# A change to a kernel

A Trainium2 kernel in raw Bass. Each change is traced through the code before it is run; then its result is given, and at the end why.

## The inputs

From the reference program:

~~~python
D_MODEL = 1024
BATCH = 1
SEQ = 512
DEPTH = 2
DEC_BATCH = 8
DEC_SEQ = 16
PAST_LEN = 256
CHUNK = 64
N_A_LAYERS = DEPTH // 2
N_B_LAYERS = DEPTH - N_A_LAYERS
MLSTM_INNER = 2 * D_MODEL
MLSTM_HEADS = 4
MLSTM_HEAD_DIM = MLSTM_INNER // MLSTM_HEADS
QKV_BLOCK = 4
CONV_WIDTH = 4
MLA_HEADS = 8
QK_NOPE_DIM = 128
QK_ROPE_DIM = 64
V_HEAD_DIM = 128
KV_LORA_RANK = 256
Q_LORA_RANK = 384
MLA_GATE_WIDTH = MLA_HEADS * V_HEAD_DIM
MLA_SCALE = 1.0 / math.sqrt(QK_NOPE_DIM + QK_ROPE_DIM)
ROPE_BASE = 10000.0
Q_BLOCK = 128
EPS = 1e-6
kernel_name = "yoco_mlstm_mla_stream_step"
~~~

The reference program's inputs, by name, type and shape:

~~~text
x_prompt: float32 [1, 512, 1024]
x_sample: float32 [8, 16, 1024]
state_mlstm_C: float32 [1, 8, 4, 512, 512]
state_mlstm_n: float32 [1, 8, 4, 512]
state_mlstm_m: float32 [1, 8, 4]
state_mlstm_conv: float32 [1, 8, 3, 2048]
cache_mla_ckv: float32 [8, 256, 256]
cache_mla_kpe: float32 [8, 256, 64]
a_norm_w: float32 [1, 1024]
a_w_in: float32 [1, 1024, 4096]
a_conv_w: float32 [1, 4, 2048]
a_conv_b: float32 [1, 2048]
a_w_q: float32 [1, 512, 4, 4]
a_w_k: float32 [1, 512, 4, 4]
a_w_v: float32 [1, 512, 4, 4]
a_w_gates: float32 [1, 6144, 8]
a_b_gates: float32 [1, 8]
a_outnorm_w: float32 [1, 2048]
a_skip: float32 [1, 2048]
a_w_out: float32 [1, 2048, 1024]
kv_norm_w: float32 [1024]
kv_w_dkv: float32 [1024, 320]
kv_latent_norm_w: float32 [256]
kv_w_uk: float32 [256, 8, 128]
kv_w_uv: float32 [256, 8, 128]
b_norm_w: float32 [1, 1024]
b_w_in: float32 [1, 1024, 1408]
b_q_norm_w: float32 [1, 384]
b_w_uq: float32 [1, 384, 1536]
b_w_out: float32 [1, 1024, 1024]
final_norm_w: float32 [1024]
~~~

## The kernel

This version passes the check below. Parts that the changes do not touch are left out, as marked.

~~~python
import math
from contextlib import ExitStack
import concourse.bass as bass
from concourse import mybir
F32 = mybir.dt.float32
BF16 = mybir.dt.bfloat16
ACT = mybir.ActivationFunctionType
ALU = mybir.AluOpType
AX_X = mybir.AxisListType.X
P = 128
SEQ, STREAMS, STEP, PAST = 512, 8, 16, 256
T = SEQ + STREAMS * STEP
# ... lines 13 to 16 left out
KD = D // P
INNER = 2 * D
NI = INNER // P
HEADS, HD = 4, 512
KH = HD // P
TAPS = 4
# ... lines 23 to 30 left out
AH = 8
PAIRS = AH // 2
# ... lines 33 to 38 left out
SLOTS = 4
CS = 4
STEPS = 2 * KH
V_CONV = 0
# ... lines 43 to 57 left out
ARENA = 36976
# ... lines 59 to 66 left out
        self.sem, self.step, self.base, self.k, self.j, self.per = sem, step, 0, 0, None, 0
# ... lines 68 to 74 left out
    def tally(self, sem, step=1):
# ... lines 76 to 79 left out
    def up(self, sem, step=1):
        self.tally(sem, step).k += 1
        return step
    def skip(self, sem, n=1, step=1):
        self.tally(sem, step).k += n
    def all(self, sem, ahead=0, step=1):
        t = self.tally(sem, step)
        v = t.value(ahead)
        return v if t.j is not None or v > 0 else None
    def next(self, sem, step=1):
        v = self.all(sem, 1, step)
        self.skip(sem, 1, step)
        return v
# ... lines 93 to 106 left out
def program(nc, i, o):
    with ExitStack() as ctx:
# ... lines 109 to 116 left out
        work = [pb("work_a", 1024), pb("work_b", 1024)]
# ... lines 118 to 128 left out
        def two(ap):
            return ap.rearrange("p (a b) -> p a b", a=2)
# ... lines 131 to 135 left out
        eps_t = sb("eps_t", [P, 1])
        ring = sb("ring", [P, SLOTS, KD, P])
        rstd = sb("rstd", [P, T])
# ... lines 139 to 145 left out
        arena = sb("arena", [P, ARENA])
        wq_rep = xc[:, NI - 1, 0:NI * 16].rearrange("p (a b c) -> p a b c", b=4, c=4)
        wqk = xc[:, NI - 1, NI * 16:2 * NI * 16].rearrange("p (a b c) -> p a b c", b=4, c=4)
        top, area = [0], [arena[:, :]]
        def shaped(view, dims):
            names = "abcde"[:len(dims)]
            return view if len(dims) == 1 else view.rearrange(f"p ({' '.join(names)}) -> p {' '.join(names)}",
                                                              **dict(zip(names, dims)))
# ... lines 154 to 157 left out
        def take(*dims):
            return shaped(cut(math.prod(dims)), dims)
# ... lines 160 to 171 left out
        Dd.fill, Dd.free = C.fill, C.free
        E = Buffers("E", (0, 1), (0, 1), range(4), range(4))
        F = Buffers("F", (0, 1), (0, 1), (), ())
        O = Buffers("O", (0, 1), (0, 1), (), ())
# ... lines 176 to 195 left out
        w_in = [sem(f"weights_in{n}") for n in range(SLOTS)]
# ... lines 197 to 199 left out
        out_w_in = sem("out_weights_in")
# ... lines 201 to 204 left out
        top[0] = c_at
# ... lines 206 to 208 left out
        top[0] = c_at
# ... lines 210 to 212 left out
        top[0] = 0
        w_mix.append(take(4, KH, P))
        top[0] = 0
# ... lines 216 to 232 left out
        top[0] = c_at
        ct = [take(4, HD) for _ in range(CS)]
        top[0] = 0
# ... lines 236 to 262 left out
        top[0] = c_at - 3688
# ... lines 264 to 288 left out
        gate_rows, b_row, a2 = arena[:, 0:HALF], rstd[:], msel
        top[0] = c_at + 4 * KH * HALF
        a_row, lf, t_row = (take(T) for _ in range(3))
        em_row, wu_row = lf, t_row
        assert top[0] <= c_at + 4 * KH * HALF + 4 * KH * P and c_at + 4 * HD * 2 <= c_at + 4 * KH * HALF
        top[0] = 0
        x1 = take(KD, T)
        xb = take(KD, T)
        gate = take(KD, T)
        og = gate
        ckv = take(RT, T)
        kpe = take(T)
# ... lines 301 to 306 stand in the diff
        kv_tok = take(LAT)
        root_at = top[0]
        lrstd, qrstd = take(T), take(T)
        pexp = [take(SEQ) for _ in range(2)]
        keys_c = take(KEYS_W)
        gate_w_mix = [take(KH, P) for _ in range(2)]
        gate_u4 = take(HALF)
        k0 = top[0]
        xk = take(KD, T)
        top[0] = k0
        osT = take(RT, AH, STREAMS, STEP)
        q0 = top[0]
        csq = take(QT, T)
        top[0] = q0
        qs = take(3, STREAMS, AH, STEP)
        assert top[0] == k0 + KD * T
        spare = [osT.rearrange("p a b c d -> p (a b c d)"), lsq.rearrange("p a b -> p (a b)")]
# ... lines 324 to 329 stand in the diff
        def c_block(at, n):
            return shaped(arena_flat[:, at:at + KD * n], (KD, n))
        XB_AT, LAT_AT, PE_AT = KD * T, 3 * KD * T, 3 * KD * T + (RT + 1 + QT + 2) * T + RT * AH * P
# ... lines 333 to 338 left out
        top[0] = 0
# ... lines 340 to 343 left out
        qn = [take(T) for _ in range(2)]
        kn = [take(SEQ) for _ in range(2)]
        vp = take(NP, 2 * P)
        ptm = [take(NP, SEQ) for _ in range(2)]
        qpe = take(T)
        top[0] = 0
        out_w = take(KD - SLOTS, KD, P)
        out_sum = take(SEQ)
        out_sq = [take(SEQ) for _ in range(2)]
        fnorm = take(D)
# ... lines 354 to 360 stand in the diff
        qb = [take(3, P) for _ in range(2)]
        pts = [take(3, P) for _ in range(2)]
        pexp_f = [take(OWN) for _ in range(2)]
# ... lines 364 to 367 left out
        def own_frames(b):
            return slice(SEQ + b * STEP, SEQ + (b + 1) * STEP)
        PROD_A, MIXED_A = 5 * (NI - 2), 4 * (NI - 2) + 2
        FIRST, SECOND, FOURTH, SIXTH, FIFTH = range(1, 6)
        OUT_PAIRS = KD // 2
        out_tile_order = [0, 1] + [n for m in range(1, OUT_PAIRS) for n in (2 * m + 1, 2 * m)]
        GATE_MM, GATE_OUT, GATE_KEPT = 7, 5, 2
        KEPT_E, MIXED_E = NI - 2 + OUT_PAIRS - 1, MIXED_A + 4 * (OUT_PAIRS - 1)
        X_MIXED = MIXED_E + 4
# ... lines 377 to 403 left out
            return [NP, *range(NP)]
        def turn_bank(h, n):
            return (later_turns if h else first_turns)[n]
# ... lines 407 to 413 stand in the diff
            return slice(32 * (n ^ 1), 32 * (n ^ 1) + 32)
        def own_tiles(ap):
            return ap.rearrange("p (b t) -> p b t", t=STEP)
# ... lines 417 to 419 left out
        def _(sp):
# ... lines 421 to 424 left out
            def first_weights(s):
                sp.dma_start(ring[:, s], i["stream"][s]).then_inc(w_in[s], c.up(w_in[s], 16))
# ... lines 427 to 440 left out
            def load_weight(n, s, user):
                if user is not None:
                    sp.wait_ge(user, c.next(user))
                sp.dma_start(ring[:, s], i["stream"][n]).then_inc(w_in[s], c.up(w_in[s], 16))
            def chunks(dram, h, part):
                return dram[h * KH:(h + 1) * KH, :, part].rearrange("c p n -> p c n")
            def load_k(h):
# ... lines 448 to 451 left out
                sp.dma_start(kc, chunks(k_dram, h, slice(0, T))).then_inc(hk_in, 16)
# ... lines 453 to 606 left out
        def _(pe):
            c = Counts(pe)
            mm = nc.tensor.matmul
            def tokens(buf, lhs, rhs, first, last):
                for a in range(2):
                    done = mm(halves(buf)[:, a, :], lhs, rhs[:, a * HALF:(a + 1) * HALF], start=first, stop=last)
# ... lines 613 to 715 left out
            def product(q, weights, tokens_of, fresh, raised):
                for k in range(KH):
                    last = mm(quarter[q], weights[:, k, :], tokens_of[:, k, :], start=fresh and k == 0, stop=k == KH - 1,
                              skip_group_check=True)
                last.then_inc(raised, c.up(raised))
            upper, lower = slice(0, KH), slice(KH, KD)
# ... lines 722 to 742 left out
            def last_products(n, s):
                pe.wait_ge(prod_kept, c.next(prod_kept))
                product(0, ring[:, 2 * s, lower, :], xh[:, lower, 0:HALF], False, prod_mm)
                pe.wait_ge(prod_sum, c.all(prod_sum, ahead=1))
                product(1, w_mix[s][:, 3], xh[:, lower, HALF:T], True, A.fill[0])
                c.skip(A.free[0])
# ... lines 749 to 931 left out
            def new_n(h, q):
                at = S_NS + q * STREAMS
                mm(small[:, at:at + STREAMS], kh[:, q, NP, :], wb[:, h, :], start=True, stop=True,
                   skip_group_check=True)
                last = mm(small[:, S_NP + q:S_NP + q + 1], kwsum[:, q, :], ones_f[:, 0:1], start=True, stop=True,
                          skip_group_check=True)
# ... lines 938 to 1005 left out
            def out_pair(m):
# ... lines 1007 to 1011 left out
                pe.wait_ge(w_in[0], c.next(w_in[0], step=16))
# ... lines 1013 to 1018 left out
                pe.wait_ge(w_in[1], c.next(w_in[1], step=16))
                out_block(bank[0], ring[:, 1], xc[:, KD:NI, 0:HALF], prod_mm)
                if first:
                    pe.wait_ge(y_mixed, 4)
                pe.wait_ge(w_in[3], c.next(w_in[3], step=16))
                c.skip(w_in[2], 1, 16)
                out_block(bank[1], ring[:, 3], y_mix[3], prod_mm)
                pe.wait_ge(pool_mixed, c.all(pool_mixed, ahead=3))
                out_block(bank[2], o_mix[1], y_mix[1], prod_mm)
                pe.wait_ge(pool_mixed, c.all(pool_mixed, ahead=4))
# ... lines 1029 to 1039 left out
            pe.wait_ge(prod_kept, c.all(prod_kept))
            pe.wait_ge(w_in[0], c.next(w_in[0], step=16))
# ... lines 1042 to 1053 left out
            def weights(slot):
                pe.wait_ge(w_in[slot], c.next(w_in[slot], step=16))
# ... lines 1056 to 1079 left out
            pe.wait_ge(rotated, c.next(rotated))
# ... lines 1081 to 1083 left out
            def sample_scores(b):
# ... lines 1085 to 1089 left out
                for r in range(3):
                    last = mm(bank[s][:, 0:OWN], qb[s][:, r, :], parts[:, r, :], start=r == 0, stop=r == 2)
                last.then_inc(E.bfill[s], c.up(E.bfill[s]))
                c.skip(E.bfree[s])
# ... lines 1094 to 1116 stand in the diff
                              start=k == 0, stop=k == KD - 1)
# ... lines 1118 to 1123 stand in the diff
                if p:
                    pe.wait_ge(gate_out, GATE_OUT * p)
                project(E, 1, lambda k: uq[:, 1, k, :], cq, QT)
                project(E, 0, lambda k: uq[:, 2, k, :], cq, QT)
                for a in range(2):
                    w = 1 - a
                    pe.wait_ge(E.free[w], c.all(E.free[w]))
                    for r in range(RT):
                        last = mm(work[w][:, 0:SEQ], uk[:, a, r, :], ckv[:, r, 0:SEQ], start=r == 0, stop=r == RT - 1)
# ... lines 1133 to 1148 left out
                def scores(t):
                    n = (t + 1) * P
                    if t == 0:
                        pe.wait_ge(rotated, c.next(rotated))
                        if p == 0:
                            pe.wait_ge(tok_ready, c.next(tok_ready))
                    for a in range(2):
                        if (due := c.all(E.bfree[a])) is not None:
                            pe.wait_ge(E.bfree[a], due)
# ... lines 1158 to 1164 left out
                def turn(t):
                    for a in range(2):
                        b = 2 + a
                        pe.wait_ge(prob_ready, c.next(prob_ready))
                        if (due := c.all(E.bfree[b])) is not None:
                            pe.wait_ge(E.bfree[b], due)
# ... lines 1171 to 1183 left out
                def gate_products():
                    s0, s1 = 2 * p % SLOTS, (2 * p + 1) % SLOTS
                    left, right = slice(0, HALF), slice(HALF, T)
                    low, high = quarter[2], quarter[3]
                    out, kept, mixed = GATE_OUT * p, KEPT_E + GATE_KEPT * p, X_MIXED + 4 * p
                    def product(dst, weights, tokens_of, fresh):
                        for k in range(KH):
                            last = mm(dst, weights[:, k, :], tokens_of[:, k, :], start=fresh and k == 0, stop=k == KH - 1,
                                      skip_group_check=True)
                            if k == KH - 1:
                                last.then_inc(gate_mm, 1)
                            yield
                    pe.wait_ge(w_in[s0], c.next(w_in[s0], step=16))
                    pe.wait_ge(E.free[1], c.all(E.free[1]))
                    yield from product(low, ring[:, s0, upper, :], xb[:, upper, left], True)
                    pe.wait_ge(pool_mixed, mixed + 2)
                    yield from product(high, gate_w_mix[1], gate_x_mix[1], True)
                    pe.wait_ge(prod_kept, kept + 1)
                    yield from product(low, ring[:, s0, lower, :], xb[:, lower, left], False)
                    pe.wait_ge(gate_out, out + 1)
                    yield from product(high, gate_w_mix[0], gate_x_mix[0], True)
                    pe.wait_ge(pool_mixed, mixed + 4)
                    pe.wait_ge(prod_kept, kept + 2)
                    yield from product(low, gate_w_mix[3], xb[:, lower, right], True)
                    pe.wait_ge(gate_out, out + 2)
                    yield from product(high, gate_w_mix[2], gate_x_mix[2], True)
                    pe.wait_ge(gate_out, out + 4)
                    pe.wait_ge(w_in[s1], c.next(w_in[s1], step=16))
# ... lines 1212 to 1248 left out
            def sample_outputs(b):
                s = b % 2
                pe.wait_ge(E.bfree[2 + s], c.all(E.bfree[2 + s]))
                if (due := c.all(F.free[s])) is not None:
                    pe.wait_ge(F.free[s], due)
                else:
                    pe.wait_ge(E.free[0], c.all(E.free[0]))
                for r in range(RT):
                    for q in range(3):
                        lhs = keys_by_token(b, 2 * q + r) if q < 2 else kv_tok[:, r * P:(r + 1) * P]
                        at = s * SEQ + r * P
                        last = mm(work[0][:, at:at + P], lhs, pts[s][:, q, :], start=q == 0, stop=q == 2)
                last.then_inc(F.fill[s], c.up(F.fill[s]))
# ... lines 1262 to 1275 stand in the diff
            for h in range(AH):
                for r in range(RT):
                    at = (h % 4) * P
                    last = mm(bank[h // 4][:, at:at + P], uv[:, r, h * P:(h + 1) * P],
# ... lines 1280 to 1285 left out
            for g, (out, tiles) in enumerate(sample_parts):
                for n, t in enumerate(tiles):
                    mm(out[:, n * P:(n + 1) * P], x1[:, t, SEQ:T], ident[:], start=n == 0, stop=False, skip_group_check=True)
            for g, (out, tiles) in enumerate(sample_parts):
                for k in range(KD):
                    if g == 0 and k == 4:
                        pe.wait_ge(E.bfree[1], c.all(E.bfree[1], ahead=1))
                    wide = (ring[:, :, k, :], out_w[:, 0:2, k, :], out_w[:, 2:4, k, :])[g]
# ... lines 1294 to 1300 stand in the diff
        @block.scalar
        def _(act):
            c = Counts(act)
            def inverse_rms(buf, width):
                op = nc.scalar.activation(two(rstd[:]), halves(buf), ACT.Sqrt, bias=eps_t[:], scale=1.0 / width)
# ... lines 1306 to 1317 left out
            def weigh(dst, src, scale, parts):
# ... lines 1319 to 1324 left out
                nc.scalar.activation(dst, src, ACT.Copy, scale=scale).then_inc(part_ready, c.up(part_ready))
# ... lines 1326 to 1330 left out
            def stage_a(n):
                s, last_x = n % 2, n == NI - 1
                if (due := c.all(tail_kept, ahead=-1)) is not None:
                    act.wait_ge(tail_kept, due)
                nc.scalar.activation(x_streams(s, 0, HIST), hist[:, n], ACT.Copy).then_inc(act_own, c.up(act_own))
# ... lines 1336 to 1339 left out
                w0 = vec[:, n * TAPS + V_CONV:n * TAPS + V_CONV + 1]
# ... lines 1341 to 1351 left out
                if n and not last_x:
                    act.wait_ge(prod_mm, c.next(prod_mm))
                    nc.scalar.activation(p1_kept, quarter[0], ACT.Copy).then_inc(prod_kept, c.up(prod_kept))
                    c.skip(prod_mm, 4)
                head, i = divmod(n, KH)
                def weigh_values(outs):
                    if i == 0 and head and outs[0] == 0:
                        act.wait_ge(v_turned, (TT + 1) * head)
                    for out in outs:
# ... lines 1361 to 1365 left out
                        for a in range(2):
# ... lines 1367 to 1370 left out
                            nc.scalar.activation(v_part[a], x, ACT.Copy, scale=w).then_inc(v_mixed, c.up(v_mixed))
# ... lines 1372 to 1451 left out
            def weights(h):
# ... lines 1453 to 1553 left out
            def query(n):
# ... lines 1555 to 1559 left out
                nc.scalar.activation(csq[:, n, :], cq[:, n, :], ACT.Square).then_inc(squares, c.up(squares))
# ... lines 1561 to 1583 left out
            nc.scalar.activation(kv_tok, bank[0][:, 0:LAT], ACT.Copy).then_inc(tok_ready, c.up(tok_ready))
# ... lines 1585 to 1589 left out
            def stage_e(p):
                for w, dst in ((0, pe_raw), (1, qn[0]), (0, qn[1])):
                    act.wait_ge(E.fill[w], c.next(E.fill[w]))
                    nc.scalar.activation(two(dst), halves(work[w]), ACT.Copy).then_inc(E.free[w], c.up(E.free[w]))
                if p:
                    act.wait_ge(gate_out, GATE_OUT * p)
                    act.wait_ge(prod_kept, KEPT_E + GATE_KEPT * p)
# ... lines 1597 to 1599 left out
                def keep_gate(n):
                    if p == PAIRS - 1:
                        return
                    act.wait_ge(gate_mm, GATE_MM * p + (3 if n else 1))
                    if n == 0 and p:
                        act.wait_ge(gate_out, GATE_OUT * p)
                    dst = gate[:, 2 * p + 2, 0:HALF] if n else gate_p1
                    nc.scalar.activation(dst, quarter[2], ACT.Copy).then_inc(prod_kept, 1)
# ... lines 1608 to 1630 left out
            def sample_queries(b):
                if b == 0:
                    act.wait_ge(E.free[1], 3 * PAIRS)
                op = nc.scalar.activation(qb[b % 2], qs[:, :, b].rearrange("p a h t -> p a (h t)"), ACT.Copy)
                op.then_inc(qb_ready, c.up(qb_ready))
            def sample_turned(b):
                s = b % 2
                if (due := c.all(F.fill[s])) is not None:
                    act.wait_ge(F.fill[s], due)
                act.wait_ge(E.bfill[2 + s], c.next(E.bfill[2 + s]))
# ... lines 1641 to 1648 stand in the diff
                nc.scalar.activation(dst, x1[:, t, 0:SEQ], ACT.Square).then_inc(out_squared, c.up(out_squared))
            for p in range(PAIRS):
                stage_e(p)
            exponentials(E, 0, pexp_f[0], OWN)
            for b in range(STREAMS):
                if b + 1 < STREAMS:
                    exponentials(E, (b + 1) % 2, pexp_f[(b + 1) % 2], OWN)
                if b + 2 < STREAMS:
# ... lines 1657 to 1664 stand in the diff
            act.wait_ge(H.fill[0], c.next(H.fill[0]))
            op = nc.scalar.activation(rstd[:, 0:SEQ], work[1][:, 0:SEQ], ACT.Sqrt, bias=eps_t[:], scale=1.0 / D)
            op.then_inc(out_root, c.up(out_root))
            for g, (out, _) in enumerate(sample_parts):
# ... lines 1669 to 1674 left out
            nc.scalar.activation(row_root, row_sum, ACT.Sqrt, bias=eps_t[:], scale=1.0 / D).then_inc(sample_norm, 1)
            act.wait_ge(sample_norm, ROOT_INVERTED)
            act.wait_ge(sample_weighed, 3)
            nc.scalar.activation(y_sample[:, SEQ:D], y_sample[:, SEQ:D], ACT.Copy, scale=row_inv).then_inc(ys_out1, 1)
        @block.vector
        def _(dve):
# ... lines 1681 to 1686 left out
            def scale_norm(out, src, w_col, inv, k, done):
                v.scalar_tensor_tensor(out[:, k, :], src[:, k, :], vec[:, w_col + k:w_col + k + 1], inv,
                                                  ALU.mult, ALU.mult).then_inc(done, c.up(done))
# ... lines 1690 to 1692 left out
            def add_square(k, done=None):
                op = v.tensor_tensor(sq[:, 0, :], sq[:, 0, :], sq[:, k, :], ALU.add)
                op.then_inc(done or dve_own, 1 if done else c.up(dve_own))
# ... lines 1696 to 1717 left out
            def slot_free(s):
                if (due := c.all(tail_kept, ahead=-1)) is not None:
                    dve.wait_ge(tail_kept, due)
            def stored(s):
                if (due := c.all(z_out[s], step=16)) is not None:
                    dve.wait_ge(z_out[s], due)
# ... lines 1724 to 1766 left out
            def mixed_x():
                dve.wait_ge(basis_x_ready, c.all(basis_x_ready))
                left, right = slice(0, HALF), slice(HALF, T)
# ... lines 1770 to 1774 left out
            def values(n, outs):
# ... lines 1776 to 1778 left out
                for out in outs:
                    for a in range(2):
# ... lines 1781 to 1783 left out
                        part = v_acc[:, out, a * HALF:(a + 1) * HALF]
# ... lines 1785 to 1844 left out
            for a in range(2):
                part, raised = slice(a * HALF, (a + 1) * HALF), gates_read if a else dve_own
# ... lines 1847 to 1849 left out
            for a in range(2):
                part, raised = slice(a * HALF, (a + 1) * HALF), gates_read if a else dve_own
# ... lines 1852 to 2051 left out
            left, right = slice(0, HALF), slice(HALF, T)
# ... lines 2053 to 2076 left out
            def both(ap):
# ... lines 2078 to 2149 left out
            def stage_e(p):
# ... lines 2151 to 2153 left out
                dve.wait_ge(rotated, c.all(rotated))
# ... lines 2155 to 2161 left out
                for a in range(2):
                    w = 1 - a
                    dve.wait_ge(E.fill[w], c.next(E.fill[w]))
                    v.tensor_copy(kn[a], work[w][:, 0:SEQ]).then_inc(E.free[w], c.up(E.free[w]))
# ... lines 2166 to 2181 left out
                def add_gate(done, out, part, u):
                    dve.wait_ge(gate_mm, GATE_MM * p + done)
                    v.tensor_tensor(out, part, u, ALU.add).then_inc(gate_out, 1)
                def gate_sums(t):
                    if t == 0:
                        dve.wait_ge(prod_kept, KEPT_E + GATE_KEPT * p + 1)
                        add_gate(2, gate_u2, quarter[3], gate_p1)
                    if t == 2:
                        dve.wait_ge(gate_out, GATE_OUT * p + 1)
                        add_gate(4, gate_u4, quarter[3], gate_u2)
                    if t == 3:
                        dve.wait_ge(gate_out, GATE_OUT * p + 2)
# ... lines 2194 to 2206 left out
                if p == PAIRS - 1:
# ... lines 2208 to 2210 left out
                if p < PAIRS - 1:
                    last_gate_sum()
            for p in range(PAIRS):
                stage_e(p)
            def add_out(t):
                w = t % 2
                dve.wait_ge(O.fill[w], c.next(O.fill[w]))
# ... lines 2218 to 2223 stand in the diff
                op = v.tensor_copy(osT[:, :, :, b, :],
                                   work[0][:, s * SEQ:s * SEQ + LAT].rearrange("p (a h t) -> p a h t", a=RT, t=STEP))
                op.then_inc(F.free[s], c.up(F.free[s]))
            dve.wait_ge(gate_mm, GATE_MM * (PAIRS - 1))
            for s in range(2):
                v.memset(own_pad[s], 0.0).then_inc(dve_own, c.up(dve_own))
            dve.wait_ge(dve_own, c.all(dve_own))
            own_probabilities(0)
# ... lines 2232 to 2243 stand in the diff
                op = v.tensor_tensor(og[:, tiles, SEQ:T], bank[g][:, :].rearrange("p (a b) -> p a b", b=P),
                                                 gate[:, tiles, SEQ:T], ALU.mult)
                op.then_inc(E.bfree[g], c.up(E.bfree[g]))
# ... lines 2247 to 2250 left out
            def finish(k, part, done):
                x = x1[:, k, part]
                op = v.scalar_tensor_tensor(x, x, vec[:, V_FN + k:V_FN + k + 1], rstd[:, part], ALU.mult, ALU.mult)
                op.then_inc(done, c.up(done))
            prompt = slice(0, SEQ)
            dve.wait_ge(out_root, c.next(out_root))
            v.reciprocal(rstd[:, prompt], rstd[:, prompt]).then_inc(dve_own, c.up(dve_own))
# ... lines 2258 to 2275 left out
        def _(pool):
            c = Counts(pool)
            g = nc.gpsimd
            g.memset(eps_t[:], EPS).then_inc(pool_own, c.up(pool_own))
# ... lines 2280 to 2308 left out
            def mixed_weights(n):
                s = n % 2
                w_x, w_z, mix = ring[:, 2 * s], ring[:, 2 * s + 1], w_mix[s]
                upper, lower = slice(0, KH), slice(KH, KD)
# ... lines 2313 to 2317 left out
                pool.wait_ge(w_in[2 * s], 16 * (n // 2 + 1))
                pool.wait_ge(w_in[2 * s + 1], 16 * (n // 2 + 1))
                g.tensor_tensor(mix[:, 0], w_z[:, upper], w_z[:, lower], ALU.add).then_inc(pool_mixed, c.up(pool_mixed))
                g.tensor_tensor(mix[:, 2], w_x[:, upper], w_z[:, upper], ALU.subtract).then_inc(pool_mixed, c.up(pool_mixed))
                pool.wait_ge(pool_mixed, c.all(pool_mixed, ahead=-1))
                g.tensor_tensor(mix[:, 1], mix[:, 0], w_x[:, upper], ALU.subtract).then_inc(pool_mixed, c.up(pool_mixed))
                pool.wait_ge(pool_mixed, c.all(pool_mixed))
                g.tensor_tensor(mix[:, 3], w_x[:, lower], mix[:, 1], ALU.subtract).then_inc(pool_mixed, c.up(pool_mixed))
# ... lines 2326 to 2449 left out
            def mixed_out_weights(m):
                if m > 1:
                    pool.wait_ge(prod_mm, out_product(m - 1, FIFTH))
                done = MIXED_A + 4 * (m - 1)
                for slot in (2, 3):
                    pool.wait_ge(w_in[slot], 16 * (NI // 2 + 1 + m))
                g.tensor_tensor(o_mix[0], ring[:, 2], ring[:, 3], ALU.add).then_inc(pool_mixed, 1)
                pool.wait_ge(w_in[0], 16 * (NI // 2 + 1 + m))
                pool.wait_ge(pool_mixed, done + 1)
                g.tensor_tensor(o_mix[1], o_mix[0], ring[:, 0], ALU.subtract).then_inc(pool_mixed, 1)
                if m > 1:
                    pool.wait_ge(C.fill[1], m)
                g.tensor_tensor(o_mix[2], ring[:, 0], ring[:, 2], ALU.subtract).then_inc(pool_mixed, 1)
                pool.wait_ge(w_in[1], 16 * (NI // 2 + 1 + m))
                pool.wait_ge(pool_mixed, done + 2)
                if m > 1:
                    pool.wait_ge(C.fill[0], m)
                g.tensor_tensor(o_mix[3], ring[:, 1], o_mix[1], ALU.subtract).then_inc(pool_mixed, 1)
# ... lines 2468 to 2499 left out
            pool.wait_ge(rotated, c.next(rotated))
            g.memset(qs[:, 2], 0.0).then_inc(masks_ready, c.up(masks_ready))
            pool.wait_ge(masks_ready, c.all(masks_ready))
            def mix_gate_tokens():
                pool.wait_ge(normed, 3 * KD)
                left, right = slice(0, HALF), slice(HALF, T)
                top_x, low_x = xb[:, 0:KH], xb[:, KH:KD]
                for n, (a, b) in enumerate(((top_x[:, :, right], top_x[:, :, left]), (low_x[:, :, right], gate_x_mix[0]),
                                            (low_x[:, :, right], top_x[:, :, right]), (low_x[:, :, left], gate_x_mix[1]))):
                    if n in (1, 3):
                        pool.wait_ge(pool_mixed, MIXED_E + n)
                        pool.wait_ge(latents_ready, 1 if n == 1 else 2)
                    g.tensor_tensor(gate_x_mix[n], a, b, ALU.subtract).then_inc(pool_mixed, 1)
            def mix_gate_weights(p):
                w0, w1 = ring[:, 2 * p % SLOTS], ring[:, (2 * p + 1) % SLOTS]
                if p:
                    pool.wait_ge(gate_mm, GATE_MM * p)
                done = X_MIXED + 4 * p
                for s in (2 * p % SLOTS, (2 * p + 1) % SLOTS):
                    pool.wait_ge(w_in[s], 16 * (NI // 2 + 7 + (p == 2)))
                g.tensor_tensor(gate_w_mix[0], w1[:, 0:KH], w1[:, KH:KD], ALU.add).then_inc(pool_mixed, 1)
                pool.wait_ge(pool_mixed, done + 1)
                g.tensor_tensor(gate_w_mix[1], gate_w_mix[0], w0[:, 0:KH], ALU.subtract).then_inc(pool_mixed, 1)
                g.tensor_tensor(gate_w_mix[2], w0[:, 0:KH], w1[:, 0:KH], ALU.subtract).then_inc(pool_mixed, 1)
                pool.wait_ge(pool_mixed, done + 2)
                g.tensor_tensor(gate_w_mix[3], w0[:, KH:KD], gate_w_mix[1], ALU.subtract).then_inc(pool_mixed, 1)
            mix_gate_tokens()
            for p in range(PAIRS):
                pool.wait_ge(E.free[0], 6 * p + 1)
                pool.wait_ge(pool_mixed, X_MIXED + 4 * p)
# ... lines 2530 to 2535 stand in the diff
                g.tensor_copy(parts[:, 0:RT, PAST:OWN], ckv[:, :, mine]).then_inc(own_kept, 1)
                g.tensor_copy(parts[:, RT, PAST:OWN], kpe[:, mine]).then_inc(own_kept, 1)
            def add_out_square(t):
                pool.wait_ge(out_squared, c.next(out_squared))
                if t:
# ... lines 2541 to 2553 stand in the diff
    return a.reshape(k, P, -1).transpose(1, 0, 2)
def _channel_order(np):
    within = np.arange(HD).reshape(P, KH).T.reshape(-1)
    return (np.arange(HEADS)[:, None] * HD + within[None, :]).reshape(-1), within
def _lay_out(np, x):
    f = np.float32
    at = lambda name: np.asarray(x[name])
# ... lines 2561 to 2565 left out
    w_in = at("a_w_in")[0]
    w_in = blocks(np.concatenate([w_in[:, order], w_in[:, INNER + order]], axis=1))
# ... lines 2568 to 2600 left out
    after = token[:, None] > token[None, :]
# ... lines 2602 to 2671 left out
~~~

## The check

Each version is built for the chip and then run in the instruction-level simulator with its race detector on. The run must end, and the outputs must be finite and agree with the reference within bounds. A version can fail by a data race, a semaphore race, a deadlock, NaN or inf, wrong values, a read of memory that it has not written, or a refusal by the build. The simulator fills memory that was never written with NaN and refuses most reads of bytes that still belong to an earlier tile.

## Change 1, to the kernel above

~~~diff
--- before.py
+++ after.py
@@ -301,6 +301,7 @@
         cq = take(QT, T)
         rope_c, rope_s = take(T), take(T)
         uv = take(RT, AH * P)
+        pe_at = top[0]
         pe_raw = take(T)
         rot = take(T)
         lsq = take(QT, T)
@@ -324,6 +325,11 @@
         gate_x_mix = [shaped(part[:, 0:KH * HALF], (KH, HALF)) for part in (*spare, keys_c, arena[:, root_at:root_at + 2 * T])]
         gate_w_mix += [shaped(part[:, KH * HALF:KH * HALF + KH * P], (KH, P)) for part in spare]
         gate_p1, gate_u2 = rstd[:, 0:HALF], rstd[:, HALF:T]
+        lsq_flat, cq_flat, raw_rot = (t.rearrange("p a b -> p (a b)") for t in (lsq, cq, arena[:, pe_at:pe_at + 2 * T].rearrange("p (a b) -> p a b", a=2)))
+        QUARTER = SEQ // 2
+        last_x_mix = [shaped(part[:, 0:KH * QUARTER], (KH, QUARTER)) for part in (lsq_flat, cq_flat, raw_rot, arena[:, root_at:root_at + 2 * T])]
+        last_w_mix = gate_w_mix[0:2] + [shaped(part[:, KH * QUARTER:KH * QUARTER + KH * P], (KH, P)) for part in (lsq_flat, cq_flat)]
+        last_p1, last_u2, last_u4 = rstd[:, 0:QUARTER], rstd[:, QUARTER:2 * QUARTER], gate_u4[:, 0:QUARTER]
         mx, nmx, rsum, rinv = take(2), take(2), take(2), take(2)
         own_pad = [take(2 * P - STEP) for _ in range(2)]
         arena_flat = arena[:, :]
@@ -354,7 +360,7 @@
         y_sample = take(D)
         sq_drop = take(SEQ)
         row_sq, row_sum, row_root, row_inv = take(3), take(1), take(1), take(1)
-        warm = take(1)
+        warm, tile_done = take(1), take(1)
         area[0] = xb.rearrange("p a b -> p (a b)")
         top[0] = 0
         keys = [take(KEYS_W) for _ in range(2)] + [keys_c]
@@ -407,7 +413,25 @@
         def score_bank(h, t):
             banks = pair_bank if h else pair_bank + [bank[2], bank[3], stream_h]
             return banks[t % len(banks)][:, 0:WID[t]]
-        out_after = {0: (0, 1), 1: (2,), 3: (3,), 4: (4,), 5: (5,)}
+        LAST_MM, LAST_TOOK = 7, 6
+        N_STRASSEN = KD // 2 - 1
+        L_FIRST, L_SECOND, L_OTHER, L_THIRD, L_FOURTH, L_FIFTH, L_SEVENTH = range(7)
+        squares_after = {0: (0, 1), 2: (2,), 3: (3,), 5: (4,), 6: (5,)}
+        kept_before_turn, kept_after_turn = {1: 1}, {3: 2, 6: 3}
+        took_after = {1: ((1, L_SECOND), (1, L_OTHER)), 2: ((1, L_THIRD), (1, L_FOURTH)), 3: ((1, L_FIFTH), (1, L_SEVENTH)),
+                      4: ((2, L_SECOND), (2, L_OTHER)), 5: ((2, L_THIRD), (2, L_FOURTH), (2, L_FIFTH)), 6: ((2, L_SEVENTH),)}
+        last_took_early, last_took_late = ((3, L_SECOND), (3, L_OTHER)), ((3, L_THIRD), (3, L_FOURTH), (3, L_FIFTH), (3, L_SEVENTH))
+        mixed_after = {3: 2, 5: 3}
+        def last_part(m, which):
+            at = ((LAST_MM * (m - 1) + which) % 2) * SEQ
+            return work[1][:, at:at + QUARTER]
+        last_mm, last_took, last_kept, last_mixed, last_tiles = gate_mm, gate_out, prod_kept, pool_mixed, y_mixed
+        LAST_KEPT, LAST_MIXED, LAST_TILES = KEPT_E + GATE_KEPT * (PAIRS - 1), X_MIXED + 4 * (PAIRS - 1), 4
+        W_MIXED, TOKENS_MIXED = (0, 8, 12), 4
+        def last_done(m, which):
+            return GATE_MM * (PAIRS - 1) + LAST_MM * (m - 1) + which + 1
+        def last_read(m, which):
+            return GATE_OUT * (PAIRS - 1) + LAST_TOOK * (m - 1) + which
         sample_parts = [(bank[2][:, :], (2, 3, 0, 1)), (bank[3][:, 0:2 * P], (4, 5)), (bank[0][:, 0:2 * P], (6, 7))]
         sample_columns = [slice(0, SEQ), slice(SEQ, SEQ + 2 * P), slice(SEQ + 2 * P, D)]
         def swapped(n):
@@ -1094,23 +1118,16 @@
             def out_weight(t, k):
                 return ring[:, (2 + t) % SLOTS, k, :] if t < SLOTS else out_w[:, t - SLOTS, k, :]
             out_order = iter([(t, k) for t in range(2) for k in range(KD - 2)]
-                             + [(t, k) for t in range(2) for k in (KD - 2, KD - 1)]
-                             + [(t, k) for t in range(2, KD) for k in range(KD)])
+                             + [(t, k) for t in range(2) for k in (KD - 2, KD - 1)])
             def out_calls(n):
                 for _ in range(n):
                     t, k = next(out_order)
                     w = t % 2
                     if k == 0:
-                        if t < SLOTS:
-                            slot = (2 + t) % SLOTS
-                            pe.wait_ge(w_in[slot], c.next(w_in[slot], step=16))
-                        else:
-                            pe.wait_ge(out_w_in, 16 * (KD - SLOTS))
-                        if (due := c.all(O.free[w])) is not None:
-                            pe.wait_ge(O.free[w], due)
-                        else:
-                            pe.wait_ge(E.free[1], c.all(E.free[1]))
-                            pe.wait_ge(gate_out, GATE_OUT * (PAIRS - 1))
+                        slot = 2 + t
+                        pe.wait_ge(w_in[slot], c.next(w_in[slot], step=16))
+                        pe.wait_ge(E.free[1], c.all(E.free[1]))
+                        pe.wait_ge(gate_out, GATE_OUT * (PAIRS - 1))
                     if t == 0 and k >= KD - 2:
                         pe.wait_ge(E.free[0], c.all(E.free[0], ahead=k - KD + 1))
                     last = mm(work[1][:, w * SEQ:(w + 1) * SEQ], out_weight(t, k), og[:, k, 0:SEQ],
@@ -1118,6 +1135,50 @@
                     if k == KD - 1:
                         last.then_inc(O.fill[w], c.up(O.fill[w]))
                         c.skip(O.free[w])
+            def last_products():
+                upper, lower, left, right = slice(0, KH), slice(KH, KD), slice(0, QUARTER), slice(QUARTER, SEQ)
+                def product(m, which, weights, tokens_of, fresh=True):
+                    for k in range(KH):
+                        last = mm(last_part(m, which), weights[:, k, :], tokens_of[:, k, :], start=fresh and k == 0,
+                                  stop=k == KH - 1, skip_group_check=True)
+                        if k == KH - 1:
+                            last.then_inc(last_mm, 1)
+                        yield
+                def took(m, which):
+                    pe.wait_ge(last_took, last_read(m, which))
+                for m in range(1, N_STRASSEN + 1):
+                    if m == 1:
+                        w0, w1 = ring[:, 0], ring[:, 1]
+                        for slot in range(2):
+                            pe.wait_ge(w_in[slot], c.next(w_in[slot], step=16))
+                        pe.wait_ge(O.free[0], c.all(O.free[0]))
+                    else:
+                        w0, w1 = out_w[:, 2 * m - 4], out_w[:, 2 * m - 3]
+                        pe.wait_ge(out_w_in, 16 * (KD - SLOTS))
+                        took(m - 1, L_FIFTH)
+                    yield from product(m, L_FIRST, w0[:, upper], og[:, upper, left])
+                    if m == 1:
+                        pe.wait_ge(O.free[1], c.all(O.free[1]))
+                        pe.wait_ge(last_mixed, LAST_MIXED + TOKENS_MIXED + 4)
+                    else:
+                        took(m - 1, L_SEVENTH)
+                    pe.wait_ge(last_mixed, LAST_MIXED + W_MIXED[m - 1] + 2)
+                    yield from product(m, L_SECOND, last_w_mix[1], last_x_mix[1])
+                    pe.wait_ge(last_kept, LAST_KEPT + m)
+                    yield from product(m, L_OTHER, w0[:, lower], og[:, lower, left], False)
+                    took(m, L_SECOND)
+                    yield from product(m, L_THIRD, last_w_mix[0], last_x_mix[0])
+                    pe.wait_ge(last_mixed, LAST_MIXED + W_MIXED[m - 1] + 4)
+                    took(m, L_OTHER)
+                    yield from product(m, L_FOURTH, last_w_mix[3], og[:, lower, right])
+                    took(m, L_THIRD)
+                    yield from product(m, L_FIFTH, last_w_mix[2], last_x_mix[2])
+                    took(m, L_FOURTH)
+                    yield from product(m, L_SEVENTH, w1[:, lower], last_x_mix[3])
+            last_calls = last_products()
+            def fill(n):
+                for _ in range(n):
+                    next(last_calls)
             def stage_e(p):
                 pe.wait_ge(pair_in, c.next(pair_in, step=16))
                 project(E, 0, lambda k: uq[:, 0, k, :], cq, QT)
@@ -1262,14 +1323,21 @@
                 c.skip(F.free[s])
             for b in range(STREAMS - 1):
                 sample_scores(b + 1)
-                out_calls(3)
+                if b:
+                    fill(5)
+                else:
+                    out_calls(3)
                 sample_turn(b)
-                out_calls(3)
+                if b:
+                    fill(5)
+                else:
+                    out_calls(1)
+                    fill(2)
                 sample_outputs(b)
             sample_turn(STREAMS - 1)
-            out_calls(4)
+            fill(8)
             sample_outputs(STREAMS - 1)
-            out_calls(6)
+            fill(14)
             for s in range(2):
                 pe.wait_ge(F.free[s], c.all(F.free[s]))
                 pe.wait_ge(E.bfree[s], c.all(E.bfree[s]))
@@ -1294,7 +1362,7 @@
                     last = mm(out, og[:, k, SEQ:T], wide, start=False, stop=k == KD - 1, skip_group_check=True)
                     if g == 0 and k == 3:
                         pe.wait_ge(out_summed, c.all(out_summed, ahead=KD - 1))
-                        pe.wait_ge(O.free[0], c.all(O.free[0]))
+                        pe.wait_ge(last_took, last_read(N_STRASSEN, L_SEVENTH))
                         op = mm(work[1][:, 0:SEQ], ones_f[:], out_sum, start=True, stop=True)
                         op.then_inc(H.fill[0], c.up(H.fill[0]))
                 last.then_inc(sample_out, 1)
@@ -1641,8 +1709,16 @@
                 op = nc.scalar.activation(pts[s].rearrange("p a b -> p (a b)"), bank[2 + s][:, 0:3 * P], ACT.Copy)
                 op.then_inc(E.bfree[2 + s], c.up(E.bfree[2 + s]))
                 c.skip(F.fill[s])
+            def keep_first(m):
+                act.wait_ge(last_mm, last_done(m, L_FIRST))
+                if m > 1:
+                    act.wait_ge(last_took, last_read(m - 1, L_SECOND))
+                nc.scalar.activation(last_p1, last_part(m, L_FIRST), ACT.Copy).then_inc(last_kept, 1)
             def square_out(t):
-                act.wait_ge(O.free[t % 2], c.next(O.free[t % 2]))
+                if t < 2:
+                    act.wait_ge(O.free[t % 2], c.next(O.free[t % 2]))
+                else:
+                    act.wait_ge(last_tiles, LAST_TILES + t - 1)
                 if t > 2:
                     act.wait_ge(out_summed, t - 2)
                 dst = out_sq[t % 2] if t else out_sum
@@ -1657,8 +1733,12 @@
                     sample_queries(b + 2)
                 if b == STREAMS - 1:
                     nc.scalar.activation(warm, eps_t[:], ACT.Sqrt).then_inc(act_own, c.up(act_own))
+                if b in kept_before_turn:
+                    keep_first(kept_before_turn[b])
                 sample_turned(b)
-                for t in out_after.get(b, ()):
+                if b in kept_after_turn:
+                    keep_first(kept_after_turn[b])
+                for t in squares_after.get(b, ()):
                     square_out(t)
             for t in (KD - 2, KD - 1):
                 square_out(t)
@@ -2218,6 +2298,39 @@
                 x = x1[:, t, 0:SEQ]
                 op = v.tensor_tensor(x, x, work[1][:, w * SEQ:(w + 1) * SEQ], ALU.add)
                 op.then_inc(O.free[w], c.up(O.free[w]))
+            def took_last(m, which):
+                left, right = slice(0, QUARTER), slice(QUARTER, SEQ)
+                even, odd = x1[:, 2 * m, 0:SEQ], x1[:, 2 * m + 1, 0:SEQ]
+                part = last_part(m, which)
+                dve.wait_ge(last_mm, last_done(m, which))
+                if which == L_SECOND:
+                    dve.wait_ge(last_kept, LAST_KEPT + m)
+                    v.tensor_tensor(last_u2, part, last_p1, ALU.add).then_inc(last_took, 1)
+                    dve.wait_ge(last_took, last_read(m, which))
+                    v.tensor_tensor(odd[:, left], odd[:, left], last_u2, ALU.add).then_inc(dve_own, c.up(dve_own))
+                    return
+                if which == L_OTHER:
+                    v.tensor_tensor(even[:, left], even[:, left], part, ALU.add).then_inc(last_took, 1)
+                    return
+                if which == L_THIRD:
+                    v.tensor_tensor(last_u4, part, last_u2, ALU.add).then_inc(last_took, 1)
+                    dve.wait_ge(last_took, last_read(m, which))
+                    both = x1[:, 2 * m:2 * m + 2, right]
+                    v.tensor_tensor(both, both, last_u4.unsqueeze(1).to_broadcast([P, 2, QUARTER]), ALU.add).then_inc(dve_own, c.up(dve_own))
+                    return
+                dve.wait_ge(dve_own, c.all(dve_own))
+                if which == L_FOURTH:
+                    v.tensor_tensor(even[:, right], even[:, right], part, ALU.add).then_inc(last_took, 1)
+                    dve.wait_ge(last_took, last_read(m, which))
+                    v.tensor_copy(tile_done, eps_t[:]).then_inc(last_tiles, 1)
+                if which == L_FIFTH:
+                    op = v.tensor_tensor(two(odd), two(odd), part.unsqueeze(1).to_broadcast([P, 2, QUARTER]), ALU.add)
+                    op.then_inc(last_took, 1)
+                    dve.wait_ge(last_took, last_read(m, which))
+                if which == L_SEVENTH:
+                    v.tensor_tensor(odd[:, left], odd[:, left], part, ALU.add).then_inc(last_took, 1)
+                    dve.wait_ge(last_took, last_read(m, which))
+                    v.tensor_copy(tile_done, eps_t[:]).then_inc(last_tiles, 1)
             def keep_sample(b):
                 s = b % 2
                 dve.wait_ge(F.fill[s], c.next(F.fill[s]))
@@ -2232,12 +2345,17 @@
             for b in range(STREAMS - 1):
                 row_max(E, (b + 1) % 2, OWN)
                 own_probabilities((b + 1) % 2)
-                for t in out_after.get(b, ()):
-                    add_out(t)
+                if b == 0:
+                    add_out(0)
+                    add_out(1)
+                for m, which in took_after.get(b, ()):
+                    took_last(m, which)
                 keep_sample(b)
-            add_out(KD - 2)
+            for m, which in last_took_early:
+                took_last(m, which)
             keep_sample(STREAMS - 1)
-            add_out(KD - 1)
+            for m, which in last_took_late:
+                took_last(m, which)
             for g in range(2):
                 dve.wait_ge(E.bfill[g], c.next(E.bfill[g]))
                 tiles = slice(4 * g, 4 * g + 4)
@@ -2530,6 +2648,32 @@
                 swap_halves()
                 if p < PAIRS - 1:
                     mix_gate_weights(p)
+            def mix_last_tokens():
+                left, right = slice(0, QUARTER), slice(QUARTER, SEQ)
+                top_y, low_y = og[:, 0:KH], og[:, KH:KD]
+                g.tensor_tensor(last_x_mix[0], top_y[:, :, right], top_y[:, :, left], ALU.subtract).then_inc(last_mixed, 1)
+                pool.wait_ge(E.free[0], 6 * PAIRS)
+                pool.wait_ge(last_mixed, LAST_MIXED + TOKENS_MIXED + 1)
+                g.tensor_tensor(last_x_mix[1], low_y[:, :, right], last_x_mix[0], ALU.subtract).then_inc(last_mixed, 1)
+                g.tensor_tensor(last_x_mix[2], low_y[:, :, right], top_y[:, :, right], ALU.subtract).then_inc(last_mixed, 1)
+                pool.wait_ge(last_mixed, LAST_MIXED + TOKENS_MIXED + 2)
+                g.tensor_tensor(last_x_mix[3], low_y[:, :, left], last_x_mix[1], ALU.subtract).then_inc(last_mixed, 1)
+            def mix_last_weights(m):
+                if m == 1:
+                    w0, w1 = ring[:, 0], ring[:, 1]
+                    for slot in range(2):
+                        pool.wait_ge(w_in[slot], 16 * (NI // 2 + 9))
+                else:
+                    w0, w1 = out_w[:, 2 * m - 4], out_w[:, 2 * m - 3]
+                    pool.wait_ge(out_w_in, 16 * (KD - SLOTS))
+                    pool.wait_ge(last_mm, last_done(m - 1, L_FIFTH))
+                done = LAST_MIXED + W_MIXED[m - 1]
+                g.tensor_tensor(last_w_mix[0], w1[:, 0:KH], w1[:, KH:KD], ALU.add).then_inc(last_mixed, 1)
+                pool.wait_ge(last_mixed, done + 1)
+                g.tensor_tensor(last_w_mix[1], last_w_mix[0], w0[:, 0:KH], ALU.subtract).then_inc(last_mixed, 1)
+                g.tensor_tensor(last_w_mix[2], w0[:, 0:KH], w1[:, 0:KH], ALU.subtract).then_inc(last_mixed, 1)
+                pool.wait_ge(last_mixed, done + 2)
+                g.tensor_tensor(last_w_mix[3], w0[:, KH:KD], last_w_mix[1], ALU.subtract).then_inc(last_mixed, 1)
             def keep_own(b):
                 pool.wait_ge(keys_in[b % 3], 16 * (b // 3 + 1))
                 parts, mine = keys_by_part(b), own_frames(b)
@@ -2541,13 +2685,20 @@
                     op = g.tensor_tensor(out_sum, out_sum, out_sq[t % 2], ALU.add)
                     op.then_inc(out_summed, c.up(out_summed))
                     pool.wait_ge(out_summed, c.all(out_summed))
-            for b in range(3):
-                keep_own(b)
+            pool.wait_ge(gate_mm, GATE_MM * (PAIRS - 1))
+            pool.wait_ge(rotated, c.all(rotated) + PAIRS)
+            mix_last_weights(1)
+            keep_own(0)
+            mix_last_tokens()
+            keep_own(1)
+            keep_own(2)
             for b in range(STREAMS):
-                for t in out_after.get(b, ()):
+                for t in squares_after.get(b, ()):
                     add_out_square(t)
                 if b + 3 < STREAMS:
                     keep_own(b + 3)
+                if b in mixed_after:
+                    mix_last_weights(mixed_after[b])
             for t in (KD - 2, KD - 1):
                 add_out_square(t)
 def _tiles(a, k):
~~~

### Trace

1. Hunks in order.
- Layout: `pe_at`; `last_x_mix`, `last_w_mix`, `last_p1/u2/u4` alias `lsq`, `cq`, `pe_raw`+`rot`, `lrstd`+`qrstd`, `gate_w_mix[0:2]`, `rstd`, `gate_u4`.
- `tile_done`: one more column.
- Constants: new schedules. `gate_mm`, `gate_out`, `prod_kept`, `pool_mixed`, `y_mixed` gain a second use.
- PE: `out_calls` keeps only tiles 0 and 1. `last_products` makes tiles 2 to 7 as three pairs of seven products in `work[1]`; `fill` interleaves them.
- PE sample loop and the norm's wait on `last_took`.
- ACT: `keep_first`, `square_out` waits, loop.
- DVE: `took_last`, loop.
- Pool: `mix_last_tokens`, `mix_last_weights`, new order with `keep_own`.

2. Generator counts. `out_order` now holds 12 + 4 = 16 calls. The old sample loop issued 7·6 + 4 + 6 = 52 of 64, so 12 come earlier; the new loop issues 3 + 1. 12 + 4 = 16, exact. `last_products` yields 3·7·4 = 84; the fills are 2 + 6·10 + 8 + 14 = 84. No StopIteration, and the last increment is issued before the last yield. Closed.

3. PSUM banks. `((LAST_MM * (m - 1) + which) % 2) * SEQ` alternates the two 2 KiB banks of `work[1]`. For m=1: FIRST 0, SECOND 1, OTHER 0, THIRD 1, FOURTH 0, FIFTH 1, SEVENTH 0; m=2 starts in bank 1. OTHER has `fresh` False and lands on FIRST's bank, with only the other bank written between; the Trainium skill's PSUM page says a matmul without `first_mm` adds where the bit is set. Is any bank written while read? OTHER waits `last_kept`, THIRD waits SECOND's take, FOURTH waits OTHER's, FIFTH waits THIRD's, SEVENTH waits FOURTH's, the next FIRST waits FIFTH's, the next SECOND waits SEVENTH's. For m=1, `O.free[0]` and `O.free[1]` cover tiles 0 and 1. The norm's matmul into bank 0 waits `last_read(N_STRASSEN, L_SEVENTH)`. Closed.

4. Semaphore values. `gate_mm` stands at 21 and FIRST of m=1 makes 22 = `last_done(1, 0)`. `gate_out` stands at 15; six takes per pair give 16 to 21, matching `last_read`. `pool_mixed`: weights +1..4, tokens +5..8, weights 2 +9..12, weights 3 +13..16, matching `(0, 8, 12)` and 4. `y_mixed`: base 4, then 5 for tile 2, matching `LAST_TILES + t - 1`. Each appended stretch has one incrementing engine. Closed.

5. Algebra. Let a,b be the upper and lower halves of w0, c,d those of w1, S=c+d. The u4 sum is S·Lr − a·Lr + a·Tr; adding (b−S+a)·Lr gives a·Tr + b·Lr, the even right. Adding (a−c)(Lr−Tr) to u4 gives c·Tr + d·Lr. u2 plus that same product plus d·(Ll−Lr+Tr−Tl) gives c·Tl + d·Ll. FIRST plus OTHER is the even left. Values are right.

6. Deadlock by trips. Calls emitted by PE: 2 after b=0, 12 after b=1, 22 after b=2, 27 then 32 in b=3. At b=1 ACT waits for FIRST (call 4), emitted before `sample_turn(1)`. At b=3 DVE needs call 28 and ACT needs call 32 after `sample_turned(3)`; both precede `sample_outputs(3)`. Pool's weights 2 follow b=3 and need call 24. Call 33 in b=4 waits for them, and Pool's b=3 work needs square 3, which follows FIRST of m=2. At b=6 DVE wants call 56 and ACT call 60, while 62 are emitted. `last_took_early` ends at 68 against 70. No cycle in these lines.

7. DVE updates. Does `took_last` update x1 twice without a wait? FOURTH, FIFTH and SEVENTH first wait `dve_own`, covering the u2 and u4 additions; each take is then waited through `last_read`. `last_p1` is rewritten only after the earlier SECOND take. The u4 broadcast is SBUF; each PSUM sum has one PSUM input. `tile_done` is rewritten only after DVE has waited through `last_read` for a take issued after the earlier rewrite, and it is never read.

8. Weight buffers. `last_w_mix[0]` and `[1]` were gate buffers, and `[2]` lies in `lsq`, also gate storage. `pool.wait_ge(gate_mm, GATE_MM * (PAIRS - 1))` means 21, so all gate readers are done. Later rewrites wait `last_done(m - 1, L_FIFTH)`, past the last reader of a mixed weight. That leaves `last_w_mix[3]`, in `cq_flat[1024:1536]`, i.e. tile 1 columns 384 to 639 and tile 2 columns 0 to 255 of `cq`.

9. Who still reads `cq`? PE's `stage_e` for p=3 reads it three times: `uq[:, 0]` into work 0, then `project(E, 1, lambda k: uq[:, 1, k, :], cq, QT)` and `project(E, 0, lambda k: uq[:, 2, k, :], cq, QT)`. The question is what makes Pool wait for the last two before its fourth write in `mix_last_weights(1)`.
- `gate_mm` 21 belongs to pair 2.
- `w_in` at 16·17 is the load following pair 2's gate weights in slots 0 and 1; the printed lines tie it to nothing in pair 3. SP's issue lines are left out.
- The pair loop's `E.free[0]` wait is 6·3+1 = 19, the `pe_raw` copy, hence only the first projection.
- `pool.wait_ge(rotated, c.all(rotated) + PAIRS)` is pair 3's rotation. Its visible input chain is `pe_raw`, then `swap_halves`, again the first projection. The rotation's own lines are left out, but PE waits on `rotated` only in `scores(0)`, after its projections, so it orders PE behind the rotation and not the reverse.

10. Is it covered elsewhere? `pool.wait_ge(E.free[0], 6 * PAIRS)` would prove the third projection done (count 20 suffices), but it stands in `mix_last_tokens`, after `mix_last_weights(1)` and `keep_own(0)`. It protects `last_x_mix[1]` in `cq` and the late `og` tiles, not `last_w_mix[3]`. PE resumes the two projections at `gate_out` 15, the point after which DVE turns to pair 3's rotation. They therefore run side by side with that rotation and Pool's mixing, so real overlap is plausible.

11. Remaining places. `last_x_mix[2]` over `pe_raw` and `rot` is behind `rotated`; `last_x_mix[3]` over the roots is behind gate completion; the Pool reads of `out_w` wait `out_w_in`. The space growth is one column.

12. Weighing: arithmetic, counts, banks and progress close. The fault found is Pool's write of `last_w_mix[3]` over `cq` while PE's second and third projections of pair 3 may still read it; no printed wait orders them. Only the left-out SP or rotation lines could supply that order. The forecast is a data race in SBUF, reported before wrong values would matter.

Verdict before the run: it fails with a data race (chance of passing: 36 in 100).

### Result

The version failed with a data race.

~~~text
RaceCondition: Single-core race (core 0)
WRITE(arena) without proper synchronization with prior op READ(arena) which is PE instruction #2000, but this WRITE is only synchronized with PE instructions through #1990.
Prior Instruction I-3224 :  PE Matmult out=[dt.float32@work_a_set+512:[[1024, 128], [1, 320]]] in=[dt.float32@arena_set+18240:[[36976, 128], [1, 320]], dt.float32@xc_set+896:[[10240, 128], [1, 128]]] start_tensor_calc=False stop_tensor_calc=False tile_size=(128, 128) tile_position=(0, 0) 
Current Instruction I-8197 :  PL TensorTensor wait:S[pool_mixed]>=88 out=[dt.float32@arena_set+18304:[[36976, 128], [1, 512]]] in=[dt.float32@ring_set+512:[[4096, 128], [1, 512]], dt.float32@arena_set+30128:[[36976, 128], [1, 512]]] op=AluOpType.subtract  update:S[pool_mixed]++1
  F
~~~

## Trying a fix

Steps 9 and 10 found it. I-8197 writes `last_w_mix[3]`, 512 columns at 18304; I-3224 (PE #2000) reads `cq` at 18240 into `work_a`, likely the third projection, while Pool covers #1990. A repair needs `E.free[0]` at 20 before `mix_last_weights(1)`.

~~~diff
--- before.py
+++ after.py
@@ -2688,4 +2688,5 @@
             pool.wait_ge(gate_mm, GATE_MM * (PAIRS - 1))
             pool.wait_ge(rotated, c.all(rotated) + PAIRS)
+            pool.wait_ge(E.free[0], 6 * (PAIRS - 1) + 2)
             mix_last_weights(1)
             keep_own(0)
~~~

Count 20 is ACT's copy into `qn[1]`, made after the third projection, and PE runs the second before it. The copy needs nothing from Pool's later work, so no cycle opens; count 21 follows PE's own wait for 20. The patch adds no tile and no increment. What remains is a second fault that the first hid, such as an alias resting on left-out lines. A pass is more likely than not. Chance of passing: 75 in 100.

The patched version passed the check.

The pass confirms that ACT's `qn[1]` copy, count 20, orders PE's `cq` reads before Pool's fourth mix; it does not settle timing, and the patched version was not run on a chip. The patch cures the fault. It gives up the overlap of those projections with the first three mixes of `mix_last_weights(1)`, which write no `cq` column. No other place to mend shows in the printed lines.

## Why change 1 failed

The rule is that, with no barrier between the two engines, the writer's wait must count an event that shows the other engine's last read of the old data complete. ACT's `qn[1]` copy is such an event: it follows the third projection's fill, and the Trainium skill's PSUM page says matmuls complete in program order, so the second is covered too. Before the change Pool wrote nothing into `cq` here, so these reads needed no order against it.

A chip can be harmed: the skill's overview page says engines run in parallel and unsynchronised access to the same memory is a real hazard, so queries could be built from mixed weights (not run).

The trace in hindsight. The forecast of a data race was right. Steps 8 to 10 decided it: the place of `last_w_mix[3]` in `cq`, the count 19 that proves only the first projection, and 20 as the count that would suffice.

Step 9 has one false claim: "PE waits on `rotated` only in `scores(0)`". Another `pe.wait_ge(rotated, c.next(rotated))` stands before `def sample_scores`. It is outside `stage_e` and leaves the finding intact.

Step 9 left the rotation and SP issue lines open. The message settles that neither orders this pair, and the patched version passed with the one wait added. The recounted 84 calls, bank alternation, `last_read` values and the algebra hold.

To carry over. When scratch is placed over a buffer that a stage reads several times, check that the new writer's wait count covers the last of those reads, and that the covering wait stands before the first write over that buffer rather than in a later helper.
